# A change to a kernel

A Trainium2 kernel in raw Bass. Each change is traced through the code before it is run; then its result is given, and at the end why.

## The inputs

From the reference program:

~~~python
D_MODEL = 1024
BATCH = 1
SEQ = 512
DEPTH = 2
CTX_LEN = 256
GRID_W = 64
HEAD_DIM = 64
NA_HEADS = 6
NA_KR = 8
NA_KW = 16
NA_QB = 16
NA_SPAN = NA_QB + NA_KW
SWA_HEADS = 6
SWA_KV_HEADS = 2
SWA_WINDOW = 128
SWA_BLOCK = 128
FNET_GROUPS = 4
FNET_GROUP_DIM = 64
NA_WIDTH = NA_HEADS * HEAD_DIM
SWA_WIDTH = SWA_HEADS * HEAD_DIM
SWA_KV_WIDTH = SWA_KV_HEADS * HEAD_DIM
FNET_WIDTH = FNET_GROUPS * FNET_GROUP_DIM
D_MIX = NA_WIDTH + SWA_WIDTH + FNET_WIDTH
D_IN = 3 * NA_WIDTH + SWA_WIDTH + 2 * SWA_KV_WIDTH + FNET_WIDTH
IN_SPLITS = (NA_WIDTH, 2 * NA_WIDTH, 3 * NA_WIDTH, 3 * NA_WIDTH + SWA_WIDTH,
             3 * NA_WIDTH + SWA_WIDTH + SWA_KV_WIDTH, 3 * NA_WIDTH + SWA_WIDTH + 2 * SWA_KV_WIDTH)
D_FF = 256 * ((8 * D_MODEL // 3 + 255) // 256)
N_SUB = 3
N_MOD = 3 * N_SUB
MACARON_WEIGHT = 0.5
ROPE_BASE = 10000.0
RMS_EPS = 1e-6
NEG_INF = -1e30
CHUNK = 64
N_META = 16
EPS = 1e-6
N_EVEN = (DEPTH + 1) // 2
N_ODD = DEPTH // 2
CONV_W = 4
LRU_WIDTH = D_MODEL
def setup_inputs(seed=0):
    out = dict(first_inputs(seed))
    for name, value in second_inputs(seed + 1).items():
        if name != "x":
            out[name + "_2"] = value
    return out
def setup_inputs(seed=0):
    import zlib
    import numpy as np
    out = dict(_drawn_inputs(seed))
    spreads = {}
    factors = {'g_pre': 7.904,
     'g_post': 8.0,
     'na_rpb': 8.0,
     'swa_sink': 8.0,
     'lru_b_a_2': 25.487,
     'lru_b_x_2': 12.716,
     'ssd_d_2': 17.777,
     'odd_norm_2': 2.676,
     'ssd_conv_b_2': 3.334,
     'ssd_norm_2': 3.876}
    for name, (base, spread) in spreads.items():
        noise = np.random.default_rng([zlib.crc32(name.encode()), seed]).standard_normal(out[name].shape)
        drawn = base * np.exp(spread * noise) if base else spread * noise
        out[name] = __import__('jax').numpy.asarray(drawn.astype(out[name].dtype))
    for name, factor in factors.items():
        out[name] = (out[name] * factor).astype(out[name].dtype)
    return out
~~~

## The kernel

This version passes the check below. Parts that the changes do not touch are left out, as marked.

~~~python
from contextlib import ExitStack, contextmanager
import numpy as np
import concourse.bass as bass
from concourse import mybir
F32 = mybir.dt.float32
F32R = mybir.dt.float32r
ALU = mybir.AluOpType
ACT = mybir.ActivationFunctionType
AX_X = mybir.AxisListType.X
P = 128
D = 1024
DT = D // P
SEQ = 512
CTX = 256
META = 16
T1 = SEQ + CTX
T2 = META + SEQ
TOT = META + SEQ + CTX
DEPTH = 2
F_TILES = 22
F_PARTS = [(0, 8), (8, 8), (16, 6)]
N_MOD = 9
HD = 64
GRID_W = 64
NEG = -1e30
EPS = 1e-6
QSCALE = HD ** -0.5
HEADS = 16
XBC_TILES = 12
RPB_W = 2 * GRID_W - 1
PRIME = 4
def columns():
    widths = [
        ("ident", 128), ("ones", 128), ("na_mask", GRID_W), ("swa_mask", 384), ("rope_rot", 128),
        ("four_cos", 128), ("four_sin", 128), ("ssd_mask", 128), ("sb_mask", 128), ("sb_keep", 128),
        ("g_pre", 48), ("g_post", 48), ("b_mod", 144), ("sink", 12), ("cond", 16),
        ("even_norm", 8), ("lru_cw", 32), ("lru_cb", 8), ("lru_ba", 8), ("lru_bx", 8), ("lru_lam", 8),
        ("ssd_cw", 48), ("ssd_cb", 12), ("ssd_d", 8), ("ssd_norm", 8), ("odd_norm", 8), ("final_norm", 8),
        ("dt_bias", 1), ("a_log", 1),
    ]
    at, n = {}, 0
    for name, w in widths:
        at[name] = (n, w)
        n += w
    return at, n
COL, N_COL = columns()
def unit_counts():
    ffn = sum(2 * n + 8 for _, n in F_PARTS)
    return {"ffn": ffn, "proj": 16, "out": 8}
class Chain:
    def __init__(self, eng, sem):
        self.eng, self.sem, self.n, self.off = eng, sem, 0, 0
    def __call__(self, ins):
        self.n += 1
        ins.then_inc(self.sem, 1)
        self.eng.wait_ge(self.sem, self.n + self.off)
    @contextmanager
    def loop(self, i, times, per):
        n = self.n
        self.off = i * per
        yield
        assert self.n == n + per
        self.n, self.off = n + per * times, 0
def build(nc, xT, ctxT, metaT, const, modw, wu, rpb, rope, four, four_c, gatew, out, stop=99):
    NU = wu.shape[0]
    BASE = 16512
    at = [BASE]
    def place(name, shape, dt, offset=None):
        size = 4 * int(np.prod(shape[1:]))
        if offset is None:
            offset = at[0]
            at[0] += (size + 31) // 32 * 32
        return nc.alloc_sbuf_tensor_at(name, shape, dt, offset=offset)
    XT = place("resid", [P, DT, TOT], F32)
    H = place("h_parts", [P, 2, DT, T1], F32R)
    a_arena = at[0]
    at[0] += 49664
    G = place("hidden_parts", [P, 2, DT, T1], F32R, a_arena)
    MODRING = place("mod_ring", [P, 6, 2, DT, P], F32, a_arena)
    QK = place("qk", [P, 10, T1], F32, a_arena)
    VT = place("v_tok", [P, 6, T1], F32, a_arena + 10 * T1 * 4)
    a_y = at[0]
    Y = place("y_acc", [P, DT, T1], F32)
    FC = place("four_dft", [P, 2, 4, SEQ], F32, a_y)
    FCC = place("four_dft_ctx", [P, 2, 2, CTX], F32, a_y + 2 * 4 * SEQ * 4)
    TB = place("na_bias", [P, 2, 16, GRID_W], F32, a_y)
    SB = place("scores", [P, 3, T1 + 8], F32, a_y + 8192)
    PT = place("probs_t", [P, 2, T1], F32, a_y + 8192 + 3 * (T1 + 8) * 4)
    RAW = place("w_raw", [P, 4, DT, P], F32)
    SPL = place("w_parts", [P, 2, 2, DT, P], F32R)
    a_t = at[0]
    at[0] += 20992
    TS = place("silu_gate", [P, 2, T1], F32, a_t + 6144)
    V = place("to_split", [P, 2, T1], F32, a_t)
    ACC = place("sq_sum", [P, T1], F32, a_t + 12288)
    SQ = place("squares", [P, 2, T1], F32, a_t + 6144)
    TN = place("normed", [P, 2, T1], F32, a_t + 6144)
    DG = place("rstd_diag", [P, T1], F32, a_t + 15360)
    FA = place("four_a", [P, 4, T1], F32, a_t + 6144)
    ROPE = place("rope_tab", [P, 2, SEQ], F32, a_y + 20480)
    RT = place("rope_tmp", [P, 2, SEQ], F32, a_t)
    K = place("const", [P, N_COL], F32)
    MODS = place("mods", [P, 144, 2], F32)
    ST = place("stats", [P, 4, 8], F32)
    SM = place("softmax_stats", [P, 3, 4], F32)
    LAM = place("lru_rates", [P, 8, 8], F32)
    PRM = place("primer", [P, 16], F32)
    assert at[0] <= 229344, at[0]
    a_h = BASE + DT * TOT * 4
    a_ht = a_h + 2 * DT * T2 * 4
    H2 = place("h2_parts", [P, 2, DT, T2], F32R, a_h)
    GWX = place("gate_wx", [P, 4, 2, 2, P], F32, a_ht)
    YA = place("lru_y_parts", [P, 2, DT, T2], F32R, a_arena)
    GWA = place("gate_wa", [P, 4, 2, 2, P], F32, a_arena + 2 * DT * T2 * 4)
    LX = place("lru_x", [P, DT, T2], F32, a_y)
    V2 = place("to_split2", [P, 2, T2], F32, a_t)
    PAD = place("conv_in", [P, 2, T2 + 8], F32, a_t + 6144)
    CV = place("conv_out", [P, 2, T2], F32, a_t + 10432)
    GR = place("gate_r", [P, 2, T2], F32, a_t + 6144)
    GI = place("gate_i", [P, 2, T2], F32, a_t + 10368)
    GA = place("gate_decay", [P, 2, T2], F32, a_t + 14592)
    GB = place("gate_sq", [P, T2], F32, a_t + 18816)
    TG = place("silu_g", [P, 2, T2], F32, a_t + 6144)
    TN2 = place("normed2", [P, 2, T2], F32, a_t + 6144)
    SQ2 = place("squares2", [P, 2, T2], F32, a_ht + 8192)
    Z = place("silu_z", [P, DT, T2], F32, a_arena)
    XS = place("ssd_x", [P, DT, T2], F32, a_arena + 16896)
    BC = place("ssd_bc", [P, 4, T2], F32, a_arena + 33792)
    CB = place("ssd_cb", [P, 1360], F32, a_arena + 42240)
    COLS = place("ssd_cols", [P, 3, 5, HEADS], F32, a_arena + 47680)
    XDT = place("ssd_xdt", [P, 5, D], F32, a_y)
    DTR = place("dt_rows", [P, 8, T2], F32, a_y)
    CUM = place("ssd_cum", [P, 1360], F32, a_t + 14656)
    EE = place("ssd_decay", [P, 2, T2], F32, a_t + 6144)
    WW = place("ssd_w", [P, 2, T2], F32, a_t + 10368)
    ACC2 = place("sq_sum2", [P, 2, T2], F32, a_ht)
    DG2 = place("rstd_diag2", [P, T2], F32, a_ht + 4224)
    KK = place("sb_k", [P, DT, T2], F32, a_arena)
    QQ = place("sb_q", [P, DT, SEQ], F32, a_arena + 16896)
    SG = place("sb_silu_g", [P, DT, SEQ], F32, a_arena + 33280)
    VV = place("sb_v", [P, 5, D], F32, a_y)
    V3 = place("to_split3", [P, 2, SEQ], F32, a_y + 20480)
    WA = place("sb_logw", [P, 3, T2], F32, a_t)
    WB = place("sb_sp", [P, 2, T2], F32, a_t + 6336)
    WC = place("sb_cum", [P, 2, T2 + 8], F32, a_t + 10560)
    WT = place("sb_wt", [P, 2, 640], F32, a_t + 14848)
    H3 = place("h3_parts", [P, 2, DT, SEQ], F32R, a_h)
    FIN = place("final", [P, DT, SEQ], F32, a_arena)
    PS = nc.alloc_psum_tensor("psum", [P, 4, 1024], F32)
    PSF = PS[:].rearrange("p a c -> p (a c)")
    def token_psum(u, nt):
        o = (u % 4) * 1024
        return PSF[:, o:o + nt * 2 * P].rearrange("p (t c) -> p t c", c=2 * P)
    def spans(T):
        return [(0, T2 // 2), (T2 // 2, T2)] if T == T2 else [(a, min(T, a + SEQ)) for a in range(0, T, SEQ)]
    def row2(t):
        return t.rearrange("p (a c) -> p a c", a=2)
    def twop(pair):
        return PS[:, pair].rearrange("p (a c) -> p a c", a=2)[:, :, 0:T2 // 2]
    def two(u):
        return twop(u % 4)
    def pad_row(j):
        return row2(PAD[:, j % 2, 3:3 + T2])
    PSO = {0: 0, SEQ: SEQ, T2 // 2: SEQ}
    sems = {}
    def sem(name):
        if name not in sems:
            sems[name] = nc.alloc_semaphore(name)
        return sems[name]
    const_in, x_in, mod_done_all = sem("const_in"), sem("x_in"), sem("mods_ready")
    mod_in = [sem(f"mod_in{s}") for s in range(6)]
    mod_used = sem("mod_used")
    raw_in = [sem(f"raw_in{s}") for s in range(4)]
    w_hi, w_split, unit_done = sem("w_hi"), sem("w_split"), sem("unit_done")
    silu_ready, psum_read = sem("silu_ready"), sem("psum_read")
    v_ready, v_hi, v_split = sem("v_ready"), sem("v_hi"), sem("v_split")
    sq_ready, sq_added, resid_ready = sem("sq_ready"), sem("sq_added"), sem("resid_ready")
    tot_ready, ms_ready, root_ready, diag_ready, rb_ready = (
        sem("tot_ready"), sem("ms_ready"), sem("root_ready"), sem("diag_ready"), sem("rstd_ready"))
    dve_step, act_step = sem("dve_step"), sem("act_step")
    cact_ready, mod_mm, mod_raw = sem("cact_ready"), sem("mod_mm"), sem("mod_raw")
    tab_in = sem("tab_in")
    tb_in = [sem("tb_in0"), sem("tb_in1")]
    rope_rot, rope_done = sem("rope_rot"), sem("rope_done")
    four_a_s, four_ev, four_b_s = sem("four_a"), sem("four_read"), sem("four_b")
    s_mm, s_ctx, s_max, s_exp, s_norm, s_tr, s_trc, s_pv = (
        sem("score_mm"), sem("score_ctx"), sem("score_max"), sem("score_exp"), sem("prob_ready"),
        sem("prob_tr"), sem("prob_tr_read"), sem("pv_done"))
    out_sem = sem("out_done")
    gate_w_in, pad_ready, conv_done, gate_mm, gate_read = (
# ... lines 191 to 204 left out
    def col(name, i=0, n=1, rows=P):
        a, w = COL[name]
        assert i + n <= w
        return K[0:rows, a + i:a + i + n]
    def mod_col(l, m, k, c):
        j = l * 72 + m * 8 + k
        return MODS[:, j, c:c + 1]
    subs = []
    for l in range(DEPTH):
        subs.append(dict(kind="ffn", l=l, s=0, T=T1))
        subs.append(dict(kind="mix", l=l, s=1, T=T1 if l < DEPTH - 1 else SEQ))
        subs.append(dict(kind="ffn", l=l, s=2, T=T1 if l < DEPTH - 1 else SEQ))
    whole = stop > len(subs)
    subs = subs[:stop]
# ... lines 219 to 240 left out
    SSD_TILES = [(128 * i, min(128 * i + 128, T2)) for i in range(5)]
    SSD_OFF = [0, 528, 928, 1200, 1344]
    def chunks(T):
        return [(0, SEQ, 0)] + ([(SEQ, T1, 1)] if T == T1 else [])
    def xt(m, T):
        return XT[:, m, META:META + T]
# ... lines 247 to 269 left out
        return steps
    with nc.Block() as block:
        @block.sync
        def _(sp):
            sp.dma_start(K[:], const).then_inc(const_in, 16)
            sp.dma_start(XT[:, :, META:META + SEQ], xT).then_inc(x_in, 16)
            sp.dma_start(XT[:, :, META + SEQ:TOT], ctxT).then_inc(x_in, 16)
            sp.dma_start(XT[:, :, 0:META], metaT).then_inc(x_in, 16)
            def mod_load(i, s):
                sp.dma_start(MODRING[:, s].rearrange("p a k m -> p (a k m)"),
                             modw[bass.ds(i * 6 + s, 1)].rearrange("a p n -> p (a n)")).then_inc(mod_in[s], 16)
            for s in range(6):
                mod_load(0, s)
            with sp.Fori(1, 12) as i:
                for s in range(6):
                    sp.wait_ge(mod_used, i * 6 + (s - 5))
                    mod_load(i, s)
            def w_load(u, s):
                sp.dma_start(RAW[:, s].rearrange("p k m -> p (k m)"),
                             wu[bass.ds(u, 1)].rearrange("a p n -> p (a n)")).then_inc(raw_in[s], 16)
            for u in range(4):
                w_load(u, u)
            loops = n_units // 4
            with sp.Fori(1, loops) as i:
                for s in range(4):
                    sp.wait_ge(w_split, i * 4 + (s - 3))
                    w_load(i * 4 + s, s)
            for u in range(loops * 4, n_units):
                sp.wait_ge(w_split, u - 3)
                w_load(u, u % 4)
        @block.gpsimd
        def _(pool):
            def low_part(u, s, i=0):
                pool.wait_ge(w_hi, u + 1)
                pool.tensor_tensor(SPL[:, s % 2, 1], RAW[:, s], SPL[:, s % 2, 0].bitcast(F32),
                                   ALU.subtract).then_inc(w_split, 1)
            loops = n_units // 4
            with pool.Fori(0, loops) as i:
                for s in range(4):
                    low_part(i * 4 + s, s)
            for u in range(loops * 4, n_units):
                low_part(u, u % 4)
        @block.scalar
        def _(act):
            step = Chain(act, act_step)
            def high_part(u0, i, j):
                u = u0 + j
                if u >= n_units:
                    return
                act.wait_ge(raw_in[u % 4], (i + (u // 4 + 1)) * 16)
                if u >= 2:
                    act.wait_ge(unit_done, i * 4 + (u - 1))
                act.activation(SPL[:, u % 2, 0], RAW[:, u % 4], ACT.Copy).then_inc(w_hi, 1)
            def split_high(dst, src, e):
                act.wait_ge(v_ready, e + 1)
                act.activation(dst, src, ACT.Copy).then_inc(v_hi, 1)
            def squares(src, T, sq, wait=None):
                for m in range(DT):
                    if wait:
                        act.wait_ge(wait[0], wait[1] + m)
                    act.wait_ge(sq_added, sq + m - 1)
                    act.activation(SQ[:, m % 2, 0:T], src(m), ACT.Square).then_inc(sq_ready, 1)
            def root(q):
                act.wait_ge(ms_ready, q + 1)
                act.activation(ST[:, 1, :], ST[:, 0, :], ACT.Sqrt).then_inc(root_ready, 1)
            def pre_apply(sub, e0, T):
                for k in range(DT):
                    split_high(H[:, 0, k, 0:T], V[:, k % 2, 0:T], e0 + k)
            def ffn(sub, b):
                T = sub["T"]
                u, e, silu, pr = b["u"], b["e"] + 8, b["silu"], b["pr"]
                for part, (f0, nf) in enumerate(F_PARTS):
                    with act.Fori(0, nf // 2) as i:
                        for j in range(4):
                            act.wait_ge(unit_done, i * 4 + (u + j + 1))
                            high_part(u, i, j + 2)
                            if j < 2:
                                act.wait_ge(v_ready, i * 2 + (e + j - 1))
                                act.activation(TS[:, j, 0:T], PS[:, (u + j) % 4, 0:T], ACT.Silu).then_inc(silu_ready, 1)
                            else:
                                split_high(G[:, 0, bass.ds(i * 2 + (j - 2), 1), 0:T].rearrange("p a t -> p (a t)"),
                                           V[:, j - 2, 0:T], i * 2 + (e + j - 2))
                    u += 2 * nf
# ... lines 353 to 357 left out
            def out_units(sub, u, pr, sq, T, accumulate):
                with act.Fori(0, 2) as i:
                    for j in range(4):
                        act.wait_ge(unit_done, i * 4 + (u + j + 1))
                        high_part(u, i, j + 2)
                        if accumulate:
                            act.wait_ge(psum_read, i * 4 + (pr + j + 1))
                            act.wait_ge(sq_added, i * 4 + (sq + j - 1))
                            act.activation(SQ[:, j % 2, 0:T], Y[:, bass.ds(i * 4 + j, 1), 0:T].rearrange("p a t -> p (a t)"),
                                           ACT.Square).then_inc(sq_ready, 1)
            def mix(sub, b):
# ... lines 369 to 375 left out
                for j in range(16):
                    act.wait_ge(unit_done, u + j + 1)
                    high_part(u, 0, j + 2)
                for r in range(4):
                    act.wait_ge(four_a_s, 4 * mx + r + 1)
# ... lines 381 to 385 left out
                def bias_load(h):
                    for hf in range(2):
                        act.dma_start(TB[hf * HD:hf * HD + HD, h % 2, 1:15, :],
                                      rpb[l * 6 + h, :, 1 - hf:15 - hf]).then_inc(tb_in[h % 2], 16)
# ... lines 390 to 393 left out
                N = len(steps)
# ... lines 395 to 423 left out
            def unit_steps(u, n):
                for j in range(n):
                    act.wait_ge(unit_done, u + j + 1)
                    high_part(u, 0, j + 2)
                    yield j
# ... lines 429 to 524 left out
            def xbc_silu(j):
                act.wait_ge(conv_done, 8 + j + 1)
                dst = XS[:, j] if j < 8 else BC[:, j - 8]
                act.activation(dst, CV[:, j % 2], ACT.Silu).then_inc(xbc_ready, 1)
            def odd_layer():
# ... lines 530 to 565 left out
                root(Q2 + 4)
            act.wait_ge(const_in, 16)
            act.activation(PRM[:, 13:14], col("ones"), ACT.Copy).then_inc(pad_ready, PRIME)
            for i, s in enumerate((silu_ready, v_hi, sq_ready)):
                act.activation(PRM[:, i:i + 1], col("ones"), ACT.Copy).then_inc(s, PRIME)
            act.activation(PRM[:, 12:13], col("ones"), ACT.Copy).then_inc(s_exp, PRIME)
            act.activation(PRM[:, 3:4], col("ones"), ACT.Copy).then_inc(s_ctx, PRIME)
            act.activation(PRM[:, 4:5], col("ones"), ACT.Copy).then_inc(s_trc, PRIME)
            act.activation(col("cond", 0, 16), col("cond", 0, 16), ACT.Silu).then_inc(cact_ready, 1)
            act.wait_ge(x_in, 48)
            high_part(0, 0, 0)
            high_part(0, 0, 1)
            T_prev = None
            for idx, sub in enumerate(subs):
                b = sub["in"]
                T = sub["T"]
                if idx == 0:
                    squares(lambda m: xt(m, T1), T1, b["sq"])
                root(b["q"])
                pre_apply(sub, b["e"], T1 if sub["kind"] == "mix" else T)
                if sub["kind"] == "ffn":
                    ffn(sub, b)
                else:
                    mix(sub, b)
                root(b["q"] + 1)
                if idx == len(subs) - 1 and whole:
                    squares(lambda m: XT[:, m, 0:T2], T2, b["sq"] + 16, wait=(resid_ready, b["xr"] + 1))
                else:
# ... lines 594 to 598 left out
        def _(dve):
            step = Chain(dve, dve_step)
            def add_squares(T, sq):
                for m in range(DT):
                    add_square(T, sq + m, m == 0)
            def add_square(T, sq, first):
                dve.wait_ge(sq_ready, sq + 1)
                dve.wait_ge(sq_added, sq)
                if first:
                    dve.tensor_copy(ACC[:, 0:T], SQ[:, 0, 0:T]).then_inc(sq_added, 1)
                else:
                    dve.tensor_tensor(ACC[:, 0:T], ACC[:, 0:T], SQ[:, (sq - PRIME) % 2, 0:T], ALU.add).then_inc(sq_added, 1)
            def rstd(q, un, T, width=D, DG=DG):
                R, nt = (P, T // P) if T % P == 0 else (88, 6)
                dve.wait_ge(tot_ready, q + 1)
                dve.tensor_scalar(ST[0:R, 0, 0:nt], PS[0:R, (un + 2) % 4, 0:nt], 1.0 / width, EPS,
                                  ALU.mult, ALU.add).then_inc(ms_ready, 1)
                dve.wait_ge(root_ready, q + 1)
                step(dve.reciprocal(ST[0:R, 2, 0:nt], ST[0:R, 1, 0:nt]))
                dve.tensor_tensor(DG[0:R, 0:R * nt].rearrange("p (j c) -> p j c", j=nt),
                                  col("ident", 0, R, R).unsqueeze(1).broadcast_to([R, nt, R]),
                                  ST[0:R, 2, 0:nt].unsqueeze(2).broadcast_to([R, nt, R]), ALU.mult).then_inc(diag_ready, 1)
            def low_split(dst, src, hi, e):
                dve.wait_ge(v_hi, e + 1)
                dve.wait_ge(v_ready, e + 1)
                dve.tensor_tensor(dst, src, hi.bitcast(F32), ALU.subtract).then_inc(v_split, 1)
            def v_free(e):
                dve.wait_ge(v_hi, e - 1)
                dve.wait_ge(v_split, e - 1)
# ... lines 628 to 658 left out
            def out_units(sub, u, pr, sq, T, first, accumulate):
                if accumulate:
                    step(dve.memset(ACC[:, 0:T], 0.0))
                dve.wait_ge(psum_read, pr)
                with dve.Fori(0, 2) as i:
                    for j in range(4):
                        y = Y[:, bass.ds(i * 4 + j, 1), 0:T].rearrange("p a t -> p (a t)")
                        ps = PS[:, (u + j) % 4, 0:T]
                        dve.wait_ge(unit_done, i * 4 + (u + j + 1))
# ... lines 668 to 675 left out
            def ffn(sub, b):
                T = sub["T"]
# ... lines 678 to 695 left out
            def mix(sub, b):
# ... lines 697 to 722 left out
                N = len(steps)
# ... lines 724 to 769 left out
            def pre_plain(q, un, T, gain, e):
                rstd(q, un, T)
                dve.wait_ge(rb_ready, q + 1)
                for k in range(DT + 1):
                    if k < DT:
                        v_free(e + k)
                        step(dve.tensor_tensor(TN2[:, k % 2], XT[:, k, 0:T2], PS[:, (un + 3) % 4, 0:T2], ALU.mult))
                        dve.tensor_scalar(V2[:, k % 2], TN2[:, k % 2], col(gain, k), None, ALU.mult).then_inc(v_ready, 1)
                    if k > 0:
                        low_split(H2[:, 1, k - 1], V2[:, (k - 1) % 2], H2[:, 0, k - 1], e + k - 1)
            def softplus(x, ax, ex, s_, s2, p_, exp_sem, n_):
                dve.wait_ge(exp_sem, n_)
                step(dve.tensor_scalar(ax, ex, 2.0, None, ALU.add))
                step(dve.reciprocal(s_, ax))
                step(dve.tensor_tensor(s_, s_, ex, ALU.mult))
                step(dve.tensor_tensor(s2, s_, s_, ALU.mult))
                step(dve.tensor_scalar(p_, s2, 1.0 / 15, None, ALU.mult))
                for n in (13, 11, 9, 7, 5, 3):
                    step(dve.scalar_tensor_tensor(p_, p_, 1.0 / n, s2, ALU.add, ALU.mult))
                step(dve.scalar_tensor_tensor(p_, p_, 1.0, s_, ALU.add, ALU.mult))
                step(dve.tensor_scalar(x, x, 0.0, None, ALU.max))
                step(dve.scalar_tensor_tensor(x, p_, 2.0, x, ALU.mult, ALU.add))
            def conv(dst, j, c, cw, cb, m):
                dve.wait_ge(pad_ready, PRIME + c + 1)
                row = PAD[:, j % 2]
                step(dve.tensor_scalar(dst, row[:, 0:T2], cw(m, 0), cb(m), ALU.mult, ALU.add))
                for tap in range(1, 4):
                    ins = dve.scalar_tensor_tensor(dst, row[:, tap:tap + T2], cw(m, tap), dst, ALU.mult, ALU.add)
                    if tap < 3:
                        step(ins)
                ins.then_inc(conv_done, 1)
                dve.wait_ge(conv_done, c + 1)
            def even_layer():
# ... lines 803 to 854 left out
                    step(dve.tensor_tensor_scan(CUM[R16, o:o + w], col("ones", 0, w, HEADS), DTR[R16, 1, a:z], 0.0, ALU.mult, ALU.add))
                    if z < T2:
                        step(dve.tensor_tensor_scan(CUM[R16, o + w:o + T2 - a], col("ones", 0, 1, HEADS).broadcast_to([HEADS, T2 - z]),
                                                    DTR[R16, 1, z:T2], 0.0, ALU.mult, ALU.add))
# ... lines 859 to 872 left out
                for i, (a, z) in enumerate(SSD_TILES):
                    dve.wait_ge(xdt_mm, i + 1)
                    R = z - a
# ... lines 876 to 878 left out
                def mask(s_):
                    i = s_ % 5
                    a, z = SSD_TILES[i]
                    dve.wait_ge(bc_mm, s_ + 1)
                    if s_ >= 2:
                        dve.wait_ge(w_ready, s_ - 1)
                    dve.tensor_tensor(EE[0:z - a, s_ % 2, 0:z - a], PS[0:z - a, s_ % 2, 0:z - a],
                                      col("ssd_mask", 0, z - a, z - a), ALU.add).then_inc(masked, 1)
                for s_ in range(-1, 80):
# ... lines 888 to 893 left out
                    R = z - a
# ... lines 895 to 1007 left out
            def sb_out(m, e):
                dve.wait_ge(sb_pv, 8 * m + 8)
                dve.wait_ge(silu_ready, SI2 + 24)
                v_free(e + m)
                dve.tensor_tensor(V3[:, m % 2], PS[:, 3, 0:SEQ], SG[:, m], ALU.mult).then_inc(v_ready, 1)
                low_split(H3[:, 1, m], V3[:, m % 2], H3[:, 0, m], e + m)
            for i, s in enumerate((psum_read, v_ready, v_split, sq_added, resid_ready, s_max, s_norm)):
                dve.memset(PRM[:, 5 + i:6 + i], 0.0).then_inc(s, PRIME)
            for s in (psum_read, v_ready, v_split, sq_added, resid_ready, s_max, s_norm):
                dve.wait_ge(s, PRIME)
            step(dve.memset(ST[:], 1.0))
            add_squares(T1, PRIME)
            dve.wait_ge(mod_mm, 1)
            dve.wait_ge(const_in, 16)
            step(dve.tensor_tensor(MODS[:], PS[:, 0, 0:288].rearrange("p (a c) -> p a c", c=2),
                                   col("b_mod", 0, 144).unsqueeze(2).broadcast_to([P, 144, 2]), ALU.add))
            for l in range(DEPTH):
                for s in range(3):
                    j = l * 72 + (3 * s + 1) * 8
                    g = (l * 3 + s) * 8
                    dve.scalar_tensor_tensor(MODS[:, j:j + 8], MODS[:, j:j + 8], 1.0,
                                             col("g_pre", g, 8).unsqueeze(2).broadcast_to([P, 8, 2]), ALU.add, ALU.mult)
                    j += 8
                    step(dve.scalar_tensor_tensor(MODS[:, j:j + 8], MODS[:, j:j + 8], 1.0 if s == 1 else 0.5,
                                                  col("g_post", g, 8).unsqueeze(2).broadcast_to([P, 8, 2]), ALU.mult, ALU.mult))
            for sub in subs:
# ... lines 1034 to 1046 left out
        def _(pe):
            last = [(None, 0)] * 4
            def stat(q, sq, un, T, ACC=ACC, DG=DG, rb=None):
                rb = (un + 3) % 4 if rb is None else rb % 4
                R, nt = (P, T // P) if T % P == 0 else (88, 6)
                pe.wait_ge(sq_added, sq)
                for j in range(nt):
                    ins = pe.matmul(PS[0:R, (un + 2) % 4, j:j + 1], ACC[:, j * R:j * R + R], col("ones"), start=True, stop=True)
                ins.then_inc(tot_ready, 1)
                pe.wait_ge(diag_ready, q + 1)
                for a in range(0, T, SEQ):
                    z = min(T, a + SEQ)
                    ins = pe.matmul(PS[:, rb, a:z], col("ones", 0, P, R), DG[0:R, a:z], start=True, stop=True)
                ins.then_inc(rb_ready, 1)
            def unit(u, i, j, src, T, KT, wait, ready=None, cap=DT, t0=0):
# ... lines 1062 to 1073 left out
            def token_units(u, src, tiles):
                pe.wait_ge(w_split, u + 2)
                for t, (tok, _) in enumerate(tiles):
                    o = (u % 4) * 1024 + t * 2 * P
                    for k in range(DT):
                        for n_, (xp, wp) in enumerate(((0, 0), (0, 1), (1, 0))):
                            ins = pe.matmul(PSF[:, o:o + 2 * P].rearrange("p (a c) -> p a c", a=2),
                                            src[:, xp, k, tok:tok + P], SPL[:, :, wp, k],
                                            start=k == 0 and n_ == 0, stop=k == DT - 1 and n_ == 2)
                ins.then_inc(unit_done, 2)
            def out_units(u, pr, src, T, KT, entry, ready, cap=DT):
                with pe.Fori(0, 2) as i:
                    for j in range(4):
                        unit(u, i, j, src, T, KT, [entry[j], (psum_read, i * 4 + (pr + j - 3))],
                             ready=ready if j == 0 else None, cap=cap)
            def ffn(sub, b):
                T = sub["T"]
                u, e, silu, pr = b["u"], b["e"] + 8, b["silu"], b["pr"]
                entry = [(psum_read, pr)] * 4
                for part, (f0, nf) in enumerate(F_PARTS):
                    with pe.Fori(0, nf // 2) as i:
                        for j in range(4):
                            free = (silu_ready, i * 2 + (silu + j - 1)) if j < 2 else (v_ready, i * 2 + (e + j - 3))
# ... lines 1097 to 1105 left out
            def mix(sub, b):
# ... lines 1107 to 1115 left out
                for r in range(4):
                    pe.matmul(PS[:, r, 0:SEQ], col("rope_rot", 0, P), QK[:, 6 + r, 0:SEQ], start=True, stop=True)\
                      .then_inc(rope_rot, 1)
                pe.wait_ge(tab_in, 48 * (mx + 1))
# ... lines 1120 to 1141 left out
                N = len(steps)
                def scores(i):
                    st, a = steps[i], a0 + i
                    pe.wait_ge(s_max, a - 1)
                    pe.wait_ge(s_ctx, a - 1)
                    q = QK[st["rows"], st["q"], st["t"] * P:st["t"] * P + P]
                    if st["lat"]:
                        k0, k1 = st["lat"]
                        pe.matmul(PS[:, a % 2, 0:k1 - k0], q, QK[st["rows"], st["k"], k0:k1], start=True, stop=True)
                    pe.matmul(PS[:, a % 2, SEQ:T1], q, QK[st["rows"], st["k"], SEQ:T1], start=True, stop=True).then_inc(s_mm, 1)
                def values(i):
                    st, a = steps[i], a0 + i
                    if i == 0 or steps[i - 1]["last"]:
                        pe.wait_ge(v_ready, e + st["ot"])
                    pe.wait_ge(s_trc, a + 1)
                    o = PS[st["rows"], 3, st["t"] * P:st["t"] * P + P]
                    nt = len(st["tt"])
                    for x, tt in enumerate(st["tt"]):
                        ins = pe.matmul(o, VT[:, tt, st["vcol"]:st["vcol"] + HD], PT[:, a % 2, x * P:x * P + P],
                                        start=x == 0, stop=x == nt - 1)
                    ins.then_inc(s_pv, 1)
# ... lines 1163 to 1179 left out
            def loop_units(u, times, src, T, entry, free, ready=None, t0=0):
                with pe.Fori(0, times) as i:
                    for j in range(4):
                        unit(u, i, j, src, T, DT, [entry[j], (free[0], i * 4 + (free[1] + j - 3))],
                             ready=ready if j == 0 else None, t0=t0)
            def even_layer():
# ... lines 1186 to 1232 left out
                def decay(s_):
                    h, i = s_ // 5, s_ % 5
                    a, z = SSD_TILES[i]
                    if s_ % 40 == 0:
                        pe.wait_ge(cb_read, 5 * (h // 8) + 5)
                    if s_ >= 2:
                        pe.wait_ge(e_ready, s_ - 1)
                    sel = col("ident", h, 1, HEADS).broadcast_to([HEADS, P])
                    for b0 in range(0, T2 - a, SEQ):
                        b1 = min(T2 - a, b0 + SEQ)
                        ins = pe.matmul(PS[:, s_ % 2, b0:b1], sel, CUM[0:HEADS, SSD_OFF[i] + b0:SSD_OFF[i] + b1], start=True, stop=True)
                    ins.then_inc(bc_mm, 1)
                for g in range(2):
                    for i, (a, z) in enumerate(SSD_TILES):
# ... lines 1247 to 1251 left out
                        for b0 in range(a, T2, SEQ):
                            b1 = min(T2, b0 + SEQ)
                            ins = pe.matmul(PS[0:z - a, c % 2, b0 - a:b1 - a], BC[:, g, a:z], BC[:, 2 + g, b0:b1], start=True, stop=True)
                        ins.then_inc(cb_mm, 1)
                    decay(40 * g)
# ... lines 1257 to 1275 left out
            def odd_layer():
# ... lines 1277 to 1292 left out
                def scores(a):
                    h, i = a // 4, a % 4
                    rows = slice((h % 2) * HD, (h % 2) * HD + HD)
                    x = META + P * (i + 1)
                    if a >= 2:
                        pe.wait_ge(logw_ready, a - 1)
                    for b0 in range(0, x, SEQ):
                        b1 = min(x, b0 + SEQ)
                        ins = pe.matmul(PS[:, a % 2, b0:b1], QQ[rows, h // 2, i * P:i * P + P], KK[rows, h // 2, b0:b1], start=True, stop=True)
                    ins.then_inc(z_mm, 1)
                scores(0)
                scores(1)
                for a in range(65):
                    if a + 2 < 64:
                        scores(a + 2)
                    if a < 64:
                        i = a % 4
                        pe.wait_ge(weight_ready, a + 1)
                        if a >= 1:
                            pe.wait_ge(wt_read, a)
                        pe.transpose(PS[0:META, 2, 0:P], WA[:, a % 3, 0:META], col("ident", 0, P))
                        for t in range(i + 1):
                            ins = pe.transpose(PS[:, 2, P + t * P:2 * P + t * P], WA[:, a % 3, META + t * P:META + t * P + P], col("ident", 0, P))
                        ins.then_inc(wt_mm, 1)
                    if a >= 1:
# ... lines 1318 to 1324 left out
                        o = PS[rows, 3, i * P:i * P + P]
                        pe.matmul(o, VV[0:META, 0, h * HD:h * HD + HD], WT[0:META, c % 2, 0:P], start=True, stop=False)
                        for t in range(i + 1):
                            ins = pe.matmul(o, VV[:, t + 1, h * HD:h * HD + HD], WT[:, c % 2, P + t * P:2 * P + t * P], start=False, stop=t == i)
                        ins.then_inc(sb_pv, 1)
                pe.wait_ge(wt_read, 64)
                pe.wait_ge(logw_ready, 64)
                u += 32
                loop_units(u, 2, H3, SEQ, [(v_ready, e + 8)] * 4, (resid_ready, XR2 + 8), ready=e)
                stat(Q2 + 4, SQB + 32, u + 8, SEQ)
            pe.wait_ge(const_in, 16)
            for s in (s_mm, s_tr, s_pv):
                pe.matmul(PS[0:1, 3, 0:1], col("ones"), col("ones"), start=True, stop=True).then_inc(s, PRIME)
            pe.wait_ge(cact_ready, 1)
            with pe.Fori(0, 12) as i:
                for s in range(6):
                    pe.wait_ge(mod_in[s], i * 16 + 16)
                    for a in range(2):
                        for k in range(DT):
                            ins = pe.matmul(PS[:, 0, bass.ds(i * 24 + (s * 4 + a * 2), 2)], MODRING[:, s, a, k],
                                            col("cond", 2 * k, 2), start=k == 0, stop=k == DT - 1)
                    ins.then_inc(mod_used, 1)
            pe.matmul(PS[0:1, 3, 0:1], col("ones"), col("ones"), start=True, stop=True).then_inc(mod_mm, 1)
            for idx, sub in enumerate(subs):
                b = sub["in"]
                T = sub["T"]
                Tp = T1 if sub["kind"] == "mix" else T
                stat(b["q"], b["sq"] + 8, b["u"], Tp)
                if sub["kind"] == "ffn":
                    ffn(sub, b)
                    un = b["u"] + 68
                else:
# ... lines 1357 to 1362 left out
        @block.sync
        def _(sp):
            for m in range(DT):
                if whole:
                    sp.wait_ge(final_ready, m + 1)
                    sp.dma_start(out[:, m], FIN[:, m]).then_inc(out_sem, 16)
                else:
                    sp.wait_ge(resid_ready, end["xr"])
                    sp.dma_start(out[:, m], XT[:, m, META:META + SEQ]).then_inc(out_sem, 16)
            sp.wait_ge(out_sem, 16 * DT)
def feat(a):
    a = np.asarray(a).reshape(-1, P)
    return a.T
def constants(i):
    K = np.zeros((P, N_COL), np.float32)
    def put(name, a):
        o, w = COL[name]
        K[:a.shape[0], o:o + w] = a
    p = np.arange(P)
    put("ident", np.eye(P))
    put("ones", np.ones((P, P)))
    c = p % GRID_W
    kc = np.arange(GRID_W)[None, :]
    ws = np.clip(c - 8, 0, GRID_W - 16)[:, None]
    put("na_mask", np.where((kc >= ws) & (kc < ws + 16), 0.0, NEG))
    rel = np.arange(384)[None, :] - P - p[:, None]
    put("swa_mask", np.where(np.abs(rel) <= 128, 0.0, NEG))
    rot = np.zeros((P, P))
    for m in range(P):
        if m % 32 < 16:
            rot[m + 16, m] = -1.0
        else:
            rot[m - 16, m] = 1.0
    put("rope_rot", rot)
    d = p % HD
    same = (p[:, None] // HD) == (p[None, :] // HD)
    ang = 2 * np.pi * ((d[:, None] * d[None, :]) % HD) / HD
    put("four_cos", np.where(same, np.cos(ang), 0.0))
    put("four_sin", np.where(same, -np.sin(ang), 0.0))
    put("ssd_mask", np.where(p[None, :] < p[:, None], NEG, 0.0))
    put("sb_mask", np.where(p[None, :] >= p[:, None], NEG, 0.0))
    put("sb_keep", np.where(p[None, :] < p[:, None], 1.0, 0.0))
    put("g_pre", feat(i["g_pre"]))
    put("g_post", feat(i["g_post"]))
    put("b_mod", feat(i["b_mod"]))
    put("sink", np.broadcast_to(i["swa_sink"].reshape(1, 12), (P, 12)))
    for name, key in (("even_norm", "even_norm_2"), ("lru_cw", "lru_conv_w_2"), ("lru_cb", "lru_conv_b_2"),
                      ("lru_ba", "lru_b_a_2"), ("lru_bx", "lru_b_x_2"), ("lru_lam", "lru_lambda_2"),
                      ("ssd_cw", "ssd_conv_w_2"), ("ssd_cb", "ssd_conv_b_2"), ("ssd_norm", "ssd_norm_2"),
                      ("odd_norm", "odd_norm_2"), ("final_norm", "final_norm_2")):
        put(name, feat(i[key]))
    put("ssd_d", feat(np.repeat(i["ssd_d_2"].reshape(-1), HD)))
    put("dt_bias", i["ssd_dt_bias_2"].reshape(HEADS, 1))
    put("a_log", i["ssd_a_log_2"].reshape(HEADS, 1))
    put("cond", np.stack([i["c"].reshape(DT, P), i["c_ctx"].reshape(DT, P)], 1).reshape(16, P).T)
    return K
def dft(n):
    a = 2 * np.pi * ((np.arange(n)[:, None] * np.arange(n)[None, :]) % n) / n
    t = np.stack([np.cos(a), np.sin(a)]) / np.sqrt(n * HD)
    return np.ascontiguousarray(t.reshape(2, n // P, P, n).transpose(2, 0, 1, 3)).astype(np.float32)
def rope_tables():
    p = np.arange(P) % HD
    t = np.arange(SEQ)
    inv = np.float32(10000.0) ** (-(np.arange(16, dtype=np.float32)) / np.float32(16))
    pos = np.where(p[:, None] < 32, t[None, :] // GRID_W, t[None, :] % GRID_W).astype(np.float32)
    ang = pos * inv[p % 16][:, None].astype(np.float32)
    return np.stack([np.cos(ang), np.sin(ang)], 1).astype(np.float32)
def units_of(w):
    k, m = w.shape[0] // P, w.shape[1] // P
    u = np.zeros((m, P, DT, P), np.float32)
    u[:, :, :k] = w.reshape(k, P, m, P).transpose(2, 1, 0, 3)
    return u
def unit_stream(i):
    us = []
    def ffn(l, s):
        w1, w2 = i["w_ffn_in"][l, s], i["w_ffn_out"][l, s]
        gate, up = units_of(w1[:, :F_TILES * P]), units_of(w1[:, F_TILES * P:])
        for f0, nf in F_PARTS:
            for f in range(f0, f0 + nf, 2):
                us.extend([gate[f:f + 2], up[f:f + 2]])
            us.append(units_of(w2[f0 * P:(f0 + nf) * P]))
    for l in range(DEPTH):
        ffn(l, 0)
        w = i["w_in"][l]
        pair = np.concatenate([np.arange(h * HD, h * HD + HD) for h in (0, 3, 1, 4, 2, 5)])
        us.append(units_of(w[:, 0:768]))
        us.append(units_of(w[:, 1152:1536][:, pair]))
        us.append(units_of(w[:, 1536:1664]))
        us.append(units_of(w[:, 768:1152]))
        us.append(units_of(w[:, 1664:1792]))
        us.append(units_of(w[:, 1792:2048]))
        wo = i["w_out"][l]
        us.append(units_of(np.concatenate([wo[0:384], wo[384:768][pair], wo[768:]])))
        ffn(l, 1)
    w = i["even_w_in_2"][0]
    us.append(units_of(w[:, 0:2 * D]))
    us.append(units_of(i["even_w_out_2"][0][0:D]))
    dt = np.zeros((D, P), np.float32)
    dt[:, 0:HEADS] = w[:, 4608:4624]
    us.append(units_of(dt))
    us.append(units_of(w[:, 3072:4608]))
    us.append(units_of(w[:, 2048:3072]))
    us.append(units_of(i["even_w_out_2"][0][D:2 * D]))
    w = i["odd_w_in_2"][0]
    q, k, v, g = (units_of(w[:, n * D:n * D + D]) for n in range(4))
    us.extend([k[0:1], v, k[1:8], q, g])
    us.append(units_of(i["odd_w_out_2"][0]))
    us.append(us[0][0:2])
    return np.concatenate(us).reshape(-1, P, D)
def tiles_of(a):
    return np.ascontiguousarray(a.T.reshape(DT, P, -1).transpose(1, 0, 2))
STOP = 99
def kernel(**inputs):
    import concourse.bacc as bacc
    from concourse.bass_utils import run_bass_kernel_spmd
    i = inputs
    rpb = np.zeros((DEPTH * 6, 15, RPB_W), np.float32)
    rpb[..., 48:79] = i["na_rpb"].reshape(DEPTH * 6, 15, 31)
    off = np.arange(GRID_W)[None, :] - np.arange(GRID_W)[:, None] + GRID_W - 1
    rpb = np.ascontiguousarray(rpb[:, :, off].transpose(0, 2, 1, 3))
    arrays = {
        "xT": tiles_of(i["x"][0]), "ctxT": tiles_of(i["ctx"][0]), "metaT": tiles_of(i["meta_2"]),
        "const": constants(i),
        "modw": np.ascontiguousarray(i["w_mod"].reshape(DEPTH, DT, P, 36, 2, P).transpose(0, 3, 2, 4, 1, 5)).reshape(72, P, 2 * D),
        "wu": unit_stream(i), "rpb": rpb, "rope": rope_tables(), "four": dft(SEQ), "four_c": dft(CTX),
        "gatew": np.ascontiguousarray(np.stack([i["lru_w_a_2"][0], i["lru_w_x_2"][0]]).reshape(
            2, 4, 2, P, 2, P).transpose(3, 0, 1, 2, 4, 5)),
    }
    nc = bacc.Bacc("TRN2", target_bir_lowering=False, num_devices=1)
    args = {k: nc.dram_tensor(k + "_dram", v.shape, F32, kind="ExternalInput").ap() for k, v in arrays.items()}
    out = nc.dram_tensor("out_dram", (P, DT, SEQ), F32, kind="ExternalOutput").ap()
    build(nc, **args, out=out, stop=STOP)
    r = run_bass_kernel_spmd(nc, [{k + "_dram": v for k, v in arrays.items()}], core_ids=[0])
    o = r.results[0]["out_dram"]
    return np.ascontiguousarray(o.transpose(2, 1, 0)).reshape(1, SEQ, D)
~~~

## The check

Each version is built for the chip and then run in the instruction-level simulator with its race detector on. The run must end, and the outputs must be finite and agree with the reference within bounds. A version can fail by a data race, a semaphore race, a deadlock, NaN or inf, wrong values, a read of memory that it has not written, or a refusal by the build. The simulator fills memory that was never written with NaN and refuses most reads of bytes that still belong to an earlier tile.

## Change 1, to the kernel above

~~~diff
--- before.py
+++ after.py
@@ -29,6 +29,7 @@
 XBC_TILES = 12
 RPB_W = 2 * GRID_W - 1
 PRIME = 4
+MOD_CHUNKS = DEPTH * N_MOD * D // SEQ
 def columns():
     widths = [
         ("ident", 128), ("ones", 128), ("na_mask", GRID_W), ("swa_mask", 384), ("rope_rot", 128),
@@ -76,7 +77,7 @@
     a_arena = at[0]
     at[0] += 49664
     G = place("hidden_parts", [P, 2, DT, T1], F32R, a_arena)
-    MODRING = place("mod_ring", [P, 6, 2, DT, P], F32, a_arena)
+    MODRING = place("mod_ring", [P, 3, DT, SEQ], F32, a_arena)
     QK = place("qk", [P, 10, T1], F32, a_arena)
     VT = place("v_tok", [P, 6, T1], F32, a_arena + 10 * T1 * 4)
     a_y = at[0]
@@ -97,6 +98,7 @@
     TN = place("normed", [P, 2, T1], F32, a_t + 6144)
     DG = place("rstd_diag", [P, T1], F32, a_t + 15360)
     FA = place("four_a", [P, 4, T1], F32, a_t + 6144)
+    MROW = place("mod_rows", [P, 3, SEQ], F32, a_t)
     ROPE = place("rope_tab", [P, 2, SEQ], F32, a_y + 20480)
     RT = place("rope_tmp", [P, 2, SEQ], F32, a_t)
     K = place("const", [P, N_COL], F32)
@@ -167,8 +169,8 @@
         if name not in sems:
             sems[name] = nc.alloc_semaphore(name)
         return sems[name]
-    const_in, x_in, mod_done_all = sem("const_in"), sem("x_in"), sem("mods_ready")
-    mod_in = [sem(f"mod_in{s}") for s in range(6)]
+    const_in, x_in = sem("const_in"), sem("x_in")
+    mod_in = [sem(f"mod_in{s}") for s in range(3)]
     mod_used = sem("mod_used")
     raw_in = [sem(f"raw_in{s}") for s in range(4)]
     w_hi, w_split, unit_done = sem("w_hi"), sem("w_split"), sem("unit_done")
@@ -178,7 +180,7 @@
     tot_ready, ms_ready, root_ready, diag_ready, rb_ready = (
         sem("tot_ready"), sem("ms_ready"), sem("root_ready"), sem("diag_ready"), sem("rstd_ready"))
     dve_step, act_step = sem("dve_step"), sem("act_step")
-    cact_ready, mod_mm, mod_raw = sem("cact_ready"), sem("mod_mm"), sem("mod_raw")
+    cact_ready, mod_row, mod_tr = sem("cact_ready"), sem("mod_row_read"), sem("mod_transposed")
     tab_in = sem("tab_in")
     tb_in = [sem("tb_in0"), sem("tb_in1")]
     rope_rot, rope_done = sem("rope_rot"), sem("rope_done")
@@ -276,13 +278,13 @@
             sp.dma_start(XT[:, :, META + SEQ:TOT], ctxT).then_inc(x_in, 16)
             sp.dma_start(XT[:, :, 0:META], metaT).then_inc(x_in, 16)
             def mod_load(i, s):
-                sp.dma_start(MODRING[:, s].rearrange("p a k m -> p (a k m)"),
-                             modw[bass.ds(i * 6 + s, 1)].rearrange("a p n -> p (a n)")).then_inc(mod_in[s], 16)
-            for s in range(6):
+                sp.dma_start(MODRING[:, s].rearrange("p k m -> p (k m)"),
+                             modw[bass.ds(i * 3 + s, 1)].rearrange("a p n -> p (a n)")).then_inc(mod_in[s], 16)
+            for s in range(3):
                 mod_load(0, s)
-            with sp.Fori(1, 12) as i:
-                for s in range(6):
-                    sp.wait_ge(mod_used, i * 6 + (s - 5))
+            with sp.Fori(1, MOD_CHUNKS // 3) as i:
+                for s in range(3):
+                    sp.wait_ge(mod_used, i * 3 + (s - 2))
                     mod_load(i, s)
             def w_load(u, s):
                 sp.dma_start(RAW[:, s].rearrange("p k m -> p (k m)"),
@@ -1017,9 +1019,14 @@
                 dve.wait_ge(s, PRIME)
             step(dve.memset(ST[:], 1.0))
             add_squares(T1, PRIME)
-            dve.wait_ge(mod_mm, 1)
+            with dve.Fori(0, MOD_CHUNKS // 3) as i:
+                for s in range(3):
+                    dve.wait_ge(mod_used, i * 3 + (s + 1))
+                    dve.wait_ge(mod_tr, i * 3 + (s + 1))
+                    dve.tensor_copy(MROW[0:2, s], PS[0:2, s, 0:SEQ]).then_inc(mod_row, 1)
+            dve.wait_ge(mod_tr, MOD_CHUNKS + 3)
             dve.wait_ge(const_in, 16)
-            step(dve.tensor_tensor(MODS[:], PS[:, 0, 0:288].rearrange("p (a c) -> p a c", c=2),
+            step(dve.tensor_tensor(MODS[:], PS[:, 3, 0:288].rearrange("p (a c) -> p a c", c=2),
                                    col("b_mod", 0, 144).unsqueeze(2).broadcast_to([P, 144, 2]), ALU.add))
             for l in range(DEPTH):
                 for s in range(3):
@@ -1336,15 +1343,25 @@
             for s in (s_mm, s_tr, s_pv):
                 pe.matmul(PS[0:1, 3, 0:1], col("ones"), col("ones"), start=True, stop=True).then_inc(s, PRIME)
             pe.wait_ge(cact_ready, 1)
-            with pe.Fori(0, 12) as i:
-                for s in range(6):
-                    pe.wait_ge(mod_in[s], i * 16 + 16)
-                    for a in range(2):
-                        for k in range(DT):
-                            ins = pe.matmul(PS[:, 0, bass.ds(i * 24 + (s * 4 + a * 2), 2)], MODRING[:, s, a, k],
-                                            col("cond", 2 * k, 2), start=k == 0, stop=k == DT - 1)
-                    ins.then_inc(mod_used, 1)
-            pe.matmul(PS[0:1, 3, 0:1], col("ones"), col("ones"), start=True, stop=True).then_inc(mod_mm, 1)
+            pe.matmul(PS[0:1, 3, 0:1], col("ones"), col("ones"), start=True, stop=True).then_inc(mod_tr, 3)
+            def mod_rows(i, s):
+                pe.wait_ge(mod_in[s], i * 16 + 16)
+                for k in range(DT):
+                    ins = pe.matmul(PS[0:2, s, 0:SEQ], col("cond", 2 * k, 2), MODRING[:, s, k], start=k == 0, stop=k == DT - 1)
+                ins.then_inc(mod_used, 1)
+            def mod_cols(i, s):
+                pe.wait_ge(mod_row, i * 3 + (s + 1))
+                for t in range(4):
+                    ins = pe.transpose(PS[:, 3, bass.ds(i * 24 + (s * 8 + 2 * t), 2)], MROW[0:2, s, t * P:t * P + P],
+                                       col("ident", 0, 2, 2))
+                ins.then_inc(mod_tr, 1)
+            with pe.Fori(0, MOD_CHUNKS // 3) as i:
+                mod_rows(i, 0)
+                mod_rows(i, 1)
+                mod_cols(i, 0)
+                mod_rows(i, 2)
+                mod_cols(i, 1)
+                mod_cols(i, 2)
             for idx, sub in enumerate(subs):
                 b = sub["in"]
                 T = sub["T"]
@@ -1483,7 +1500,8 @@
     arrays = {
         "xT": tiles_of(i["x"][0]), "ctxT": tiles_of(i["ctx"][0]), "metaT": tiles_of(i["meta_2"]),
         "const": constants(i),
-        "modw": np.ascontiguousarray(i["w_mod"].reshape(DEPTH, DT, P, 36, 2, P).transpose(0, 3, 2, 4, 1, 5)).reshape(72, P, 2 * D),
+        "modw": np.ascontiguousarray(i["w_mod"].reshape(DEPTH, DT, P, -1, SEQ).transpose(0, 3, 2, 1, 4)).reshape(
+            MOD_CHUNKS, P, DT * SEQ),
         "wu": unit_stream(i), "rpb": rpb, "rope": rope_tables(), "four": dft(SEQ), "four_c": dft(CTX),
         "gatew": np.ascontiguousarray(np.stack([i["lru_w_a_2"][0], i["lru_w_x_2"][0]]).reshape(
             2, 4, 2, P, 2, P).transpose(3, 0, 1, 2, 4, 5)),
~~~

### Trace

1. The hunks, in diff order:
   - `MOD_CHUNKS` is new: 2*9*1024//512 = 36.
   - `MODRING` becomes [P, 3, 8, 512] at `a_arena`.
   - `MROW` [P, 3, 512] is new at `a_t`.
   - `mod_in` shrinks to three semaphores; `mod_done_all`, `mod_mm` and `mod_raw` go; `mod_row` and `mod_tr` arrive.
   - SP: three slots, `Fori(1, 12)`, waits on `mod_used`.
   - DVE: a 12-trip loop after `add_squares(T1, PRIME)` copies PS slots 0..2 into `MROW`; `MODS` now reads PS slot 3.
   - PE: `mod_rows` and `mod_cols` replace the direct column matmuls.
   - Host: `modw` is laid out as [36, P, 4096].

2. Host layout and ring size. `w_mod` reshaped to (2, 8, 128, 18, 512) and transposed by (0, 3, 2, 1, 4) gives (2, 18, 128, 8, 512), hence 36 chunks of 128 x 4096. A slot is 8*512*4 = 16384 bytes per partition, and three slots take 49152 against the 49664 reserved. `MROW` takes 3*512*4 = 6144 bytes, from `a_t` up to exactly `a_t + 6144`, where `SQ` begins; `ACC` begins at `a_t + 12288`. The squares and the rows do not share bytes. `V` shares them, but its writers come later on DVE. Space holds.

3. Ring reuse. SP loads chunk 3i+s after `mod_used >= i*3 + (s - 2)`. For i=1, s=0 this is 1, so chunk 0 is consumed; for i=6, s=1 it is 17, the count after chunk 16, which used the same slot; for i=11, s=2 it is 33, the count after chunk 32. Each slot has its own `mod_in[s]`, and PE waits for `i*16 + 16`, the full count of that trip. The next load of the slot waits on the matmuls that read it, so no two loads of one slot are in flight. Sound.

4. Operands and columns. `mod_rows` has stationary `col("cond", 2 * k, 2)` [128, 2], moving [128, 512] and output [2, 512] in fp32, one 2 KiB bank; slots 0, 1, 2 start banks 0, 2, 4. `mod_cols` transposes [2, 128] with a 2x2 identity into [128, 2] at column `i*24 + s*8 + 2*t` = 2*(4n+t), where n = 3i+s. The last columns are 264+16+6 = 286 and 287, inside the 288 read. Feature tile 4n+t is the index j of `mod_col`. Does the transpose's clearing of bits hurt its neighbours? The Trainium skill's PSUM page says `first_mm` clears bits, not data, and nothing accumulates in slot 3 here, so earlier columns stay.

5. `MROW` and PSUM handshakes. `mod_tr` is primed by 3. DVE for chunk n waits `mod_tr >= n+1`, which from n=3 on means n-2 real increments, covering chunk n-3 of the same slot. For n=0, 1, 2 the primer is enough. The final wait `MOD_CHUNKS + 3` = 39 is the primer plus all 36. PE rewrites PS slot s of trip i+1 only after `mod_cols(i, s)` waited on `mod_row >= 3i+s+1`, set by the DVE copy that reads it. DVE reading bank 0 can coincide with PE writing bank 2, which are separate banks. No race is seen inside the handshake.

6. The waits that went with the removed block. Formerly PE ran all the modulation chunks needing only `mod_in` and `cact_ready`; DVE entered only at `mod_mm`, after the end. Now PE's `mod_cols(0, 0)` needs `pe.wait_ge(mod_row, i * 3 + (s + 1))` = 1, and `mod_row` is incremented only by the DVE loop. Where does DVE stand when that is needed? The loop follows `add_squares(T1, PRIME)` in DVE's program.

7. What `add_squares` needs. Its first call executes `dve.wait_ge(sq_ready, sq + 1)` with sq = 4, so 5. The ACT primer brings `sq_ready` to `PRIME` = 4; the fifth count must come from `squares(lambda m: xt(m, T1), T1, b["sq"])` at idx 0. (`b["sq"]` is set in left-out lines, but any real square comes from that call or later.)

8. What ACT does before `squares`. After `act.wait_ge(x_in, 48)` come `high_part(0, 0, 0)` and `high_part(0, 0, 1)`. The first runs `act.wait_ge(raw_in[u % 4], (i + (u // 4 + 1)) * 16)`, which is `raw_in[0] >= 16`. Could something besides the weight load raise `raw_in[0]`? The only increment printed is `.then_inc(raw_in[s], 16)` in `w_load`, and the ACT primers printed name `pad_ready`, `silu_ready`, `v_hi`, `sq_ready`, `s_exp`, `s_ctx` and `s_trc`, not `raw_in`.

9. When SP reaches `w_load`. `for u in range(4): w_load(u, u)` stands after `with sp.Fori(1, MOD_CHUNKS // 3) as i:`, so SP must pass every `mod_used` wait first, up to 33. First trip i=1: `mod_used >= 1`, then 2, then 3.

10. The hand run of the first trip. SP loads slots 0, 1, 2. PE does `mod_rows(0, 0)` (`mod_used` = 1) and `mod_rows(0, 1)` (`mod_used` = 2), then stops in `mod_cols(0, 0)` at `mod_row >= 1`. SP passes the waits for 1 and 2, issues chunks 3 and 4, and stops at `mod_used >= 3`. The third count needs `mod_rows(0, 2)`, which PE issues only after `mod_cols(0, 0)`. ACT is held at `raw_in[0] >= 16`, DVE at `sq_ready >= 5`.

11. Closing the ring of waits: PE waits for DVE (`mod_row`), DVE for ACT (`sq_ready`), ACT for SP's weight load (`raw_in[0]`), SP for PE (`mod_used`). Does any other engine break it? Pool's first act is `pool.wait_ge(w_hi, u + 1)`, which needs ACT's `high_part`; it raises only `w_split`. Each of the four programs is in order, and the four waits are unconditional. In the earlier version SP's waits depended only on PE, and PE's only on SP and the early ACT step, so the weight loads were always reached.

12. Remaining places, briefly. `cact_ready` is raised by ACT before its `high_part` wait, so PE does start. PE has waited `const_in` before using `ident`. The primer matmul into PS slot 3 at column 0 precedes the transposes in PE program order, and MATMULs complete in program order by the skill's TensorE page. Left-out lines of `even_layer`, `odd_layer`, `mix` and the like come after this startup and cannot release it.

13. Weighing. Layout, capacity, counts and bank use all hold; the only fault found is the startup cycle of step 11. It holds on every schedule, with `mod_used` fixed at 2 and `mod_row` at 0, before any output is written. The forecast is that the run will stop in a deadlock in the first modulation trip.

Verdict before the run: it deadlocks (chance of passing: 3 in 100).

### Result

The version deadlocked.

~~~text
DeadlockException: Deadlock detected!
simulate(): machine quiescent with 18 timeline(s) still parked — deadlock:
  core 0 I-229: parked on SemWait { wait: SyncWait { sync_type: semaphore, id: 110, ant_name: Some("w_hi"), wait_mode: sem_ge_reg, wait_value: None, wait_reg: Some("Pool_tmp_226") }, receive_overhead_ns: 35 }
  core 0 I-25939: parked on SemWait { wait: SyncWait { sync_type: semaphore, id: 105, ant_name: Some("mod_used"), wait_mode: sem_ge_reg, wait_value: None, wait_reg: Some("SP_tmp_132") }, receive_overhead_ns: 0 }
  core 0 I-26205: parked on SemWait { wait: SyncWait { sync_type: semaphore, id: 129, ant_name: Some("mod_row_read"), wait_mode: sem_ge_reg, wait_value: None, wait_reg: Some("PE_tmp_12523") }, receive_overhead_ns: 12 }
  core 0 I-263: parked on SemWait { wait: SyncWait { sync_type: semaphore, id: 106, ant_name: Some("raw_in0"), wait_mode: sem_ge_imm, wait_value: Some(16), wait_reg: None }, receive_overhead_ns: 8 }
[cut]
~~~

## Trying a fix

Step 11 found this ring: the message parks PE on `mod_row_read`, SP on `mod_used`, `raw_in0` at 16 and Pool on `w_hi`. The DVE entry is cut. A repair can let DVE serve `mod_row` before it waits for squares, so `add_squares` moves behind the copy loop.

~~~diff
--- before.py
+++ after.py
@@ -1019,5 +1019,4 @@
                 dve.wait_ge(s, PRIME)
             step(dve.memset(ST[:], 1.0))
-            add_squares(T1, PRIME)
             with dve.Fori(0, MOD_CHUNKS // 3) as i:
                 for s in range(3):
@@ -1026,4 +1025,5 @@
                     dve.tensor_copy(MROW[0:2, s], PS[0:2, s, 0:SEQ]).then_inc(mod_row, 1)
             dve.wait_ge(mod_tr, MOD_CHUNKS + 3)
+            add_squares(T1, PRIME)
             dve.wait_ge(const_in, 16)
             step(dve.tensor_tensor(MODS[:], PS[:, 3, 0:288].rearrange("p (a c) -> p a c", c=2),
~~~

DVE's copy loop then needs only PE, and PE needs SP, DVE and the early `cact_ready`, so all 36 chunks drain and SP reaches `w_load`. ACT may wait after two squares, but nothing in the loop needs it. `stat` writes PS slot 3 only after `diag_ready`, which follows the `MODS` read. The remaining risk is a fault in the transposes or in a left-out line that the deadlock hid. Chance of passing: 88 in 100.

The patched version passed the check.

The run confirms that, with `high_part` before `squares` on ACT, the copy loop must not stand behind `add_squares` while the weight loads stand behind SP's modulation loop, and the transposes pass with it; the patched version was not run on a chip. The patch cures the fault and keeps the whole change. It gives up the overlap of DVE's first sums with PE's modulation loop. Issuing the first four `w_load` calls before SP's loop is another place, untested. The forecast on `stat` and PS slot 3 takes the first `b["u"]` as 0, from left-out lines.

## Why change 1 failed

The rule that decides the case is that in-order programs whose unconditional waits form a cycle never get past it; it comes from the code. Formerly PE's modulation loop waited for no DVE result, which protected the order of `add_squares` on DVE and of `high_part` before `squares` on ACT.

A chip would hang too (not run): the Trainium skill's hang guide names unsatisfiable semaphore waits as a cause.

The trace in hindsight. Steps 6 to 11 decided it, and recounted they hold, as do 36 chunks, 49152 ring bytes, 33 as SP's last threshold and 39 as DVE's. The printed part of the message does not show DVE's wait, which rests on the code; the patched version, which moves only the `add_squares` call that makes this wait, supports it. Step 7 leans on `b["sq"]`, set in left-out lines, but the conclusion holds without it. Step 4's bit-clearing answer was never reached by the failing run; the patched version keeps the transposes and passed in the simulator.

To carry over. When a change makes one engine wait for another inside a start-up loop that formerly waited for nothing from it, follow that engine's earlier waits in program order, through every producer, back to the loop.
